# A change to a kernel

A Trainium2 kernel in Tile. Each change is traced through the code before it is run; then its result is given, and at the end why.

## The reference

~~~python
import math
import jax, jax.numpy as jnp
from jax import lax
import numpy as np
D_MODEL = 2048
BATCH = 1
SEQ = 256
DEPTH = 2
MIX_WIDTH = D_MODEL
GLA_HEADS = 8
GLA_DV = (MIX_WIDTH // 2) // GLA_HEADS
GLA_DK = GLA_DV // 2
GLA_GATE_RANK = 16
GLA_GATE_TAU = 16.0
GLA_CHUNK = 64
SB_HEADS = 8
SB_DH = (MIX_WIDTH // 2) // SB_HEADS
SB_BLOCK = 128
D_FF = 4 * D_MODEL
EPS = 1e-6
COL_SIZES = (
    GLA_HEADS * GLA_DK,
    GLA_HEADS * GLA_DK,
    GLA_HEADS * GLA_DV,
    GLA_HEADS * GLA_DV,
    GLA_GATE_RANK,
    SB_HEADS * SB_DH,
    SB_HEADS * SB_DH,
    SB_HEADS * SB_DH,
)
D_IN = sum(COL_SIZES)
COL_SPLITS = tuple(int(v) for v in np.cumsum(COL_SIZES)[:-1])
kernel_name = "hybrid_gla_stickbreaking_parallel_heads"
def rms_norm(x, g):
    xf = x.astype(jnp.float32)
    y = xf * lax.rsqrt(jnp.mean(xf * xf, axis=-1, keepdims=True) + EPS)
    return (y * g.astype(jnp.float32)).astype(x.dtype)
def split_heads(t, n_heads):
    b, s, _ = t.shape
    return t.reshape(b, s, n_heads, -1).transpose(0, 2, 1, 3)
def gla_chunked(q, k, v, log_a):
    b_, h_, t_, dk = q.shape
    dv = v.shape[-1]
    n = t_ // GLA_CHUNK
    f32 = jnp.float32
    q = q.astype(f32).reshape(b_, h_, n, GLA_CHUNK, dk) * (dk ** -0.5)
    k = k.astype(f32).reshape(b_, h_, n, GLA_CHUNK, dk)
    v = v.astype(f32).reshape(b_, h_, n, GLA_CHUNK, dv)
    g = log_a.astype(f32).reshape(b_, h_, n, GLA_CHUNK, dk)
    bcum = jnp.cumsum(g, axis=3)
    b_last = bcum[:, :, :, -1:, :]
    q_e = q * jnp.exp(bcum)
    k_e = k * jnp.exp(-bcum)
    causal = jnp.tril(jnp.ones((GLA_CHUNK, GLA_CHUNK), dtype=bool))
    scores = jnp.einsum('bhncd,bhnsd->bhncs', q_e, k_e)
    scores = jnp.where(causal, scores, 0.0)
    o_intra = jnp.einsum('bhncs,bhnse->bhnce', scores, v)
    k_dec = k * jnp.exp(b_last - bcum)
    u = jnp.einsum('bhncd,bhnce->bhnde', k_dec, v)
    decay = jnp.exp(b_last[:, :, :, 0, :])
    def step(state, inp):
        d, uu = inp
        return d[..., None] * state + uu, state
    s0 = jnp.zeros((b_, h_, dk, dv), f32)
    _, s_prev = lax.scan(step, s0, (jnp.moveaxis(decay, 2, 0), jnp.moveaxis(u, 2, 0)))
    s_prev = jnp.moveaxis(s_prev, 0, 2)
    o_inter = jnp.einsum('bhncd,bhnde->bhnce', q_e, s_prev)
    return (o_intra + o_inter).reshape(b_, h_, t_, dv)
def stick_breaking_attention(q, k, v):
    b_, h_, t_, d = q.shape
    n_blocks = t_ // SB_BLOCK
    qf = q.astype(jnp.float32)
    kf = k.astype(jnp.float32)
    vf = v.astype(jnp.float32)
    scale = 1.0 / math.sqrt(d)
    key_pos = jnp.arange(t_)
    def one_block(i):
        start = i * SB_BLOCK
        qb = lax.dynamic_slice_in_dim(qf, start, SB_BLOCK, axis=2)
        z = jnp.einsum('bhqd,bhkd->bhqk', qb, kf) * scale
        q_pos = start + jnp.arange(SB_BLOCK)
        mask = key_pos[None, :] < q_pos[:, None]
        log_beta = jax.nn.log_sigmoid(z)
        log_1m = jnp.where(mask, jax.nn.log_sigmoid(-z), 0.0)
        suffix = lax.cumsum(log_1m, axis=3, reverse=True) - log_1m
        a = jnp.where(mask, jnp.exp(log_beta + suffix), 0.0)
        return jnp.einsum('bhqk,bhkd->bhqd', a, vf)
    out = lax.map(one_block, jnp.arange(n_blocks))
    return jnp.moveaxis(out, 0, 2).reshape(b_, h_, t_, d)
def hybrid_layer(x, attn_norm, w_in, w_gate_up, b_gate, gla_out_norm,
                 sb_q_norm, sb_k_norm, sb_out_norm, w_o, mlp_norm, w_up, w_down):
    b_, s_, _ = x.shape
    h = rms_norm(x, attn_norm)
    proj = jnp.einsum('bsd,de->bse', h, w_in)
    g_q, g_k, g_v, g_gate, g_lr, s_q, s_k, s_v = jnp.split(proj, COL_SPLITS, axis=-1)
    gate_logits = jnp.einsum('bsr,re->bse', g_lr, w_gate_up) + b_gate
    log_a = jax.nn.log_sigmoid(gate_logits.astype(jnp.float32)) / GLA_GATE_TAU
    o_gla = gla_chunked(split_heads(g_q, GLA_HEADS), split_heads(g_k, GLA_HEADS),
                        split_heads(g_v, GLA_HEADS), split_heads(log_a, GLA_HEADS))
    o_gla = rms_norm(o_gla.transpose(0, 2, 1, 3), gla_out_norm).astype(x.dtype)
    o_gla = o_gla * jax.nn.silu(g_gate.reshape(b_, s_, GLA_HEADS, GLA_DV))
    o_gla = o_gla.reshape(b_, s_, GLA_HEADS * GLA_DV)
    sq = rms_norm(split_heads(s_q, SB_HEADS), sb_q_norm)
    sk = rms_norm(split_heads(s_k, SB_HEADS), sb_k_norm)
    o_sb = stick_breaking_attention(sq, sk, split_heads(s_v, SB_HEADS))
    o_sb = rms_norm(o_sb.transpose(0, 2, 1, 3), sb_out_norm).astype(x.dtype)
    o_sb = o_sb.reshape(b_, s_, SB_HEADS * SB_DH)
    mixed = jnp.concatenate([o_gla, o_sb], axis=-1)
    x = x + jnp.einsum('bse,ed->bsd', mixed, w_o)
    hm = rms_norm(x, mlp_norm)
    up = jnp.square(jax.nn.relu(jnp.einsum('bsd,df->bsf', hm, w_up)))
    return x + jnp.einsum('bsf,fd->bsd', up, w_down)
def setup_inputs(seed: int = 0) -> dict:
    key = jax.random.key(seed)
    ks = jax.random.split(key, 16)
    f32 = jnp.float32
    nrm = lambda k, shape, s: jax.random.normal(k, shape, f32) * s
    gain = lambda k, shape: 1.0 + 0.02 * jax.random.normal(k, shape, f32)
    return {
        "x": jax.random.normal(ks[0], (BATCH, SEQ, D_MODEL), f32),
        "attn_norm": gain(ks[1], (DEPTH, D_MODEL)),
        "w_in": nrm(ks[2], (DEPTH, D_MODEL, D_IN), D_MODEL ** -0.5),
        "w_gate_up": nrm(ks[3], (DEPTH, GLA_GATE_RANK, GLA_HEADS * GLA_DK), GLA_GATE_RANK ** -0.5),
        "b_gate": nrm(ks[4], (DEPTH, GLA_HEADS * GLA_DK), 0.1),
        "gla_out_norm": gain(ks[5], (DEPTH, GLA_DV)),
        "sb_q_norm": gain(ks[6], (DEPTH, SB_DH)),
        "sb_k_norm": gain(ks[7], (DEPTH, SB_DH)),
        "sb_out_norm": gain(ks[8], (DEPTH, SB_DH)),
        "w_o": nrm(ks[9], (DEPTH, MIX_WIDTH, D_MODEL), MIX_WIDTH ** -0.5),
        "mlp_norm": gain(ks[10], (DEPTH, D_MODEL)),
        "w_up": nrm(ks[11], (DEPTH, D_MODEL, D_FF), D_MODEL ** -0.5),
        "w_down": nrm(ks[12], (DEPTH, D_FF, D_MODEL), D_FF ** -0.5),
    }
def reference(x, attn_norm, w_in, w_gate_up, b_gate, gla_out_norm, sb_q_norm,
              sb_k_norm, sb_out_norm, w_o, mlp_norm, w_up, w_down):
    for l in range(DEPTH):
        x = hybrid_layer(x, attn_norm[l], w_in[l], w_gate_up[l], b_gate[l], gla_out_norm[l],
                         sb_q_norm[l], sb_k_norm[l], sb_out_norm[l], w_o[l],
                         mlp_norm[l], w_up[l], w_down[l])
    return x
_drawn_inputs = setup_inputs
def setup_inputs(seed=0):
    import zlib
    import numpy as np
    out = dict(_drawn_inputs(seed))
    spreads = {}
    factors = {'b_gate': 2.973,
     'gla_out_norm': 6.064,
     'sb_q_norm': 7.746,
     'sb_k_norm': 8.0,
     'sb_out_norm': 3.82}
    for name, (base, spread) in spreads.items():
        noise = np.random.default_rng([zlib.crc32(name.encode()), seed]).standard_normal(out[name].shape)
        drawn = base * np.exp(spread * noise) if base else spread * noise
        out[name] = __import__('jax').numpy.asarray(drawn.astype(out[name].dtype))
    for name, factor in factors.items():
        out[name] = (out[name] * factor).astype(out[name].dtype)
    return out
~~~

## The kernel

This version passes the check below. Parts that the changes do not touch are left out, as marked.

~~~python
import heapq
import math
from contextlib import ExitStack, nullcontext
import concourse.bass as bass
import concourse.tile as tile
from concourse import mybir
from concourse._compat import with_exitstack
from concourse.masks import make_identity
F32 = mybir.dt.float32
F32R = mybir.dt.float32r
BF16 = mybir.dt.bfloat16
AF = mybir.ActivationFunctionType
ALU = mybir.AluOpType
AX = mybir.AxisListType
P = 128
EPS = 1e-6
WARM0, WARM1, WARM2, WARM3 = 10, 2, 3, 1
T2 = 5
NORMS = 4
EARLY = 0.0
# ... lines 21 to 41 stand in the diff
KEPT = tuple(i for i in FASTO if i not in FASTO0)
NEAR = {(l, c): 3.5 for l in range(2) for c in (1024, 1280, 1536, 1792, 2048, 2560)}
SOON = (("k", 0),)
ACTS = 17
MM, TR, V2, V1, A2, A1 = 0.227, 0.108, 1.15, 0.61, 1.0, 0.55
LAND, ADD = 7.0, 6.0
RING, LOWS, ADDS, RAWS = 5, 4, 2, 5
NX = {"sxh": len(FASTU), "sx": max(len(FASTD), len(FASTO))}
DEPTH = 2
D = 2048
T = 256
NT = T // P
KT = D // P
DFF = 4 * D
H = 8
DK = 64
DV = 128
CHUNK = 64
RANK = 16
GATE_TAU = 16.0
NEG = -1e30
C_GQ, C_GK, C_GV, C_GG = 0, 512, 1024, 2048
C_LR = 3072
C_SQ, C_SK, C_SV = 3088, 4112, 5136
class Plan:
    GAP = 0.06
    SAME = {"DVE": 0.115, "ACT": 0.06}
    CALM = 0.5
    class Hold:
        def __init__(self, kind):
            self.kind = kind
            self.m = None
            self.left = 0
    class Piece:
        def __init__(self, engine, length, fn, deps, lag):
# ... lines 77 to 88 left out
    def flat(deps):
        out = []
        for d in deps:
            out.extend(Plan.flat(d) if isinstance(d, (list, tuple)) else [d])
# ... lines 93 to 100 left out
    def take(self, kind, piece):
        hold = Plan.Hold(kind)
        piece.takes.append(hold)
        return hold
    def release(self, hold, *pieces):
        for p in Plan.flat(pieces):
            p.frees.append(hold)
            hold.left += 1
    def run(self, stock):
# ... lines 110 to 136 left out
        free = dict.fromkeys(("PE", "SP", "POOL", "DVE", "ACT", "NONE"), 0.0)
        left = {p: len(p.deps) for p in self.pieces}
        at = dict.fromkeys(self.pieces, 0.0)
        ready = {"DVE": [], "ACT": [], "NONE": [], "APART": []}
        pool = {k: list(v) for k, v in stock.items()}
        order, events, count = [], [], 0
# ... lines 143 to 162 left out
        while events:
# ... lines 164 to 174 left out
            for e in free:
# ... lines 176 to 186 left out
                order.append(p)
# ... lines 188 to 207 left out
        assert len(order) == len(self.pieces)
        for p in order:
# ... lines 210 to 230 left out
):
# ... lines 232 to 241 left out
    wpool = ctx.enter_context(tc.tile_pool(name="weights", bufs=3, side="right"))
# ... lines 243 to 246 left out
    def open_scope(space, **want):
# ... lines 248 to 250 left out
        for key, bufs in want.items():
            pools[key] = es.enter_context(
                tc.tile_pool(
                    name=nm(key), bufs=bufs, reuse_waits="tile",
# ... lines 255 to 258 left out
    def act_tile(dt, shape=(P, 4, T)):
        return apool.tile(list(shape), dt, tag="act", name=nm("act"))
# ... lines 261 to 267 left out
    MLP = ("whi5", "dlo", "sxh", "sx", "ts", "raw2")
    MANUAL = {mybir.EngineType.PE, mybir.EngineType.DVE, mybir.EngineType.Activation}
    def tmp(tag, shape, dt=F32, bufs=2):
        pool = pools["att"] if tag in ATT else pools["mlp"] if tag in MLP else tpool
        return pool.tile(list(shape), dt, tag=tag, name=nm(tag), bufs=bufs)
# ... lines 273 to 288 left out
    def new_kdz():
        kdz["t"] = tmp("kdz", [P, 3, 512], bufs=1)
        nc.gpsimd.memset(kdz["t"], 0.0)
    def build_constants(holds):
        for key, shape, dt in (
            ("ident16", (P, P), BF16), ("mask16", (P, P), BF16), ("tri", (P, P), F32R),
            ("nones", (P, P), F32R), ("gmask", (P, CHUNK), F32), ("reset", (P, T), F32),
        ):
            kc[key] = tmp(key, shape, dt, bufs=1)
# ... lines 298 to 306 left out
        tri_f, nones_f = (t2_tile(hold)[:, :P] for hold in holds)
# ... lines 308 to 328 left out
        kc["lrT"] = tmp("lrT", [RANK + 1, T], bufs=1)
# ... lines 330 to 335 left out
    def load_gains(b, srcs, hold=None, queue=nc.sync):
        r = 0
        graw[b] = t2_tile(hold)[: (NA, NB)[b], :P]
        for key, src, n in srcs:
# ... lines 340 to 342 left out
            cols[key] = (b, r, n)
# ... lines 344 to 349 left out
    def gain(key, l, k=0):
        b, r0, n = cols[key]
        c = r0 + l * n + k
        return gcol[b][:, c : c + 1]
    def load_gate_up(l):
        kc["wg"] = tmp("wg", [RANK + 1, 512], bufs=1)
# ... lines 356 to 358 left out
    def load_small(hold):
        load_gains(1, (
            ("sq", sb_q_norm, 1), ("sk", sb_k_norm, 1), ("mlp", mlp_norm, KT),
            ("gla", gla_out_norm, 1), ("so", sb_out_norm, 1),
        ), hold)
    def finish_small():
        turn_gains(1)
        rq, rk = cols["sq"][1], cols["sk"][1]
# ... lines 367 to 375 left out
        for i in range(parts) if which is None else which:
            c = n * 512 + i * w
            nc.sync.dma_start(xb[n][:, :, i * w : (i + 1) * w], xv[:, :, c : c + w])
    clock = [0]
    held = []
    newest = {}
    def after(n, fn):
        held.append((clock[0] + n, fn))
    def tick():
        clock[0] += 1
        due = [h for h in held if h[0] <= clock[0]]
        for h in due:
            held.remove(h)
        with ExitStack() as es:
            for ins in newest.values():
                es.enter_context(tc.issue_after(ins))
            for h in due:
                h[1]()
    def inv_rms_parts(ss, n, width, own=None):
        y, t = own or (stat(n), stat(n))
        def mean():
            nc.vector.tensor_scalar(ss, ss, 1.0 / width, EPS, ALU.mult, ALU.add)
        def root():
            nc.scalar.activation(y, ss, AF.Ln)
            nc.scalar.activation(y, y, AF.Exp, scale=-0.5)
        def step():
            nc.vector.tensor_tensor(t, y, y, ALU.mult)
            nc.vector.scalar_tensor_tensor(t, t, -0.5, ss, ALU.mult, ALU.mult)
            nc.vector.scalar_tensor_tensor(y, t, 1.5, y, ALU.add, ALU.mult)
        return y, (mean, root, step)
    class Operand:
        def __init__(self, key):
            self.key = key
            self.t = {}
# ... lines 410 to 415 stand in the diff
        def parts(self, k):
            t = self.t[k // 2]
            return t[:, k % 2, 0, :], t[:, k % 2, 1, :]
        def both(self, k):
            return self.t[k // 2][:, k % 2].rearrange("p a t -> p (a t)")
    def keeps(op, i):
        return op.key == "hT" or op.key == "mixed" and i in KEPT
# ... lines 423 to 429 stand in the diff
        todo = []
        def sums():
            a11, a21, a12, a22 = (t[:, k, r * P : (r + 1) * P] for k in range(2) for r in range(2))
            n = 4 if keep else 3
            e.append(t2_tile(hold)[:, : n * P].rearrange("p (k c) -> p k c", c=P))
            s = e[0][:, 3, :] if keep else a21
            nc.vector.tensor_tensor(s, a21, a22, ALU.subtract)
            nc.vector.tensor_tensor(e[0][:, 0, :], a11, s, ALU.subtract)
            nc.vector.tensor_tensor(
                e[0][:, 1:3, :], t.rearrange("p k (r c) -> p k r c", c=P)[:, 1],
                e[0][:, :1, :].to_broadcast([P, 2, P]), ALU.subtract,
            )
# ... lines 442 to 448 stand in the diff
                        op.fourth[i] = tmp("sx", [P, 3, 2, P], F32R, bufs=NX["sx"])[:, :1]
                    else:
                        if "t" not in op.fourth:
                            op.fourth["t"] = act_tile(F32R, (P, 4, 2, P))
                        op.fourth[i] = op.fourth["t"][:, f : f + 1]
                    todo.append((op.fourth[i], e[0][:, 3:]))
            if i not in op.t:
                todo.append((op.pair(i), t))
            for d, src in todo:
                nc.scalar.activation(d[:, :, 0, :], src, AF.Copy)
        def low():
            for d, src in todo:
                nc.vector.tensor_tensor(d[:, :, 1, :], src, f32(d[:, :, 0, :]), ALU.subtract)
        return sums, high, low
    def operand_parts(op, n, h2, key, l, place):
        i = 2 * n + h2
        got = []
        def turn():
            pt = place()
            for j in range(2):
                for tt in range(NT):
                    c = (2 * h2 + j) * P
                    nc.tensor.transpose(
                        pt[:, j * T + tt * P : j * T + (tt + 1) * P],
                        xb[n][:, tt, c : c + P], ident,
                    )
            got.extend((pt[:, j * T : (j + 1) * T], gain(key, l, 2 * i + j)) for j in range(2))
        def high():
            d = op.pair(i)
            for j, (src, g) in enumerate(got):
                his.append(
                    nc.scalar.activation(d[:, j, 0, :], src, AF.Copy, scale=g).ins
                )
        def low():
# ... lines 483 to 494 left out
    def norm_operand(op, n, key, l, between=None):
        both = [operand_parts(op, n, h2, key, l, ps_tile) for h2 in range(2)]
        got = None
        for h2, (turn, high, low, scaled) in enumerate(both):
# ... lines 499 to 504 left out
            if i in FASTR:
                k = FASTR.index(i)
                if k % 2 == 0:
                    turned0["t"] = act_tile(F32, (P, 2, 2, T))
# ... lines 509 to 523 left out
    def weight_loads(w2d, r0, c0, kt, width, fine=False, halves=1):
        raw = wpool.tile([P, kt, 2048 // kt], F32, tag="raw", name=nm("raw"))
        src = w2d[r0 : r0 + kt * P, c0 : c0 + width].rearrange("(k p) n -> p k n", p=P)
        step = 1 if fine else kt // halves
        def issue(s):
            nc.sync.dma_start(raw[:, s : s + step, :width], src[:, s : s + step, :])
        return raw, [lambda s=s: issue(s) for s in range(0, kt, step)]
    def weight_parts(w2d, r0, c0, kt, width, fine=False, halves=1, order=lambda k: None,
                     begun=None):
        full = 2048 // kt
        raw, loads = begun or weight_loads(w2d, r0, c0, kt, width, fine, halves)
        for issue in loads:
            issue()
        for s in range(2):
# ... lines 538 to 541 left out
            for q in range(0, hk, step):
                r = raw[:, s * hk + q : s * hk + q + step, :width]
                h = hi[:, q : q + step, :width]
                dep = order(s * hk + q)
# ... lines 546 to 552 left out
    def first_unit(op, w2d, c0, width, hooks, order, ahead):
        acc = [new_bank(m) for m in (5, 7)]
        for i in range(4):
            def prep(i):
                return list(weight_parts(
                    w2d, 4 * i * P, c0, 4, width, halves=2, order=lambda k: order(i, k),
# ... lines 559 to 580 left out
    hT = Operand("hT")
# ... lines 582 to 591 left out
    begun = weight_parts(
        w_in[0], 0, C_GV, 4, 512, fine=True, order=lambda k: his[max(1, k)],
# ... lines 594 to 599 left out
    parts0 = [norm_operand(hT, 0, "attn", 0, begin)]
# ... lines 601 to 603 left out
    def next_x(n):
        load_x(n)
        with tc.issue_after(st["mm"]):
            norm_operand(hT, n, "attn", 0)
# ... lines 608 to 610 left out
        after((3, 5, 6, 7)[n], lambda n=n: norm_squares(n, ssq_first))
    u0 = first_unit(
        hT, w_in[0], C_GV, 512, hooks,
        lambda i, k: his[4 * i + 3], parts0,
    )
    gv0 = act_tile(F32, (P, NT, 512))
# ... lines 617 to 620 left out
    add, aside, take, release = plan.add, plan.aside, plan.take, plan.release
# ... lines 622 to 625 left out
    count = {"load": 0, "high": 0}
# ... lines 627 to 632 left out
        before = got[-DEEP[kind]] if len(got) >= DEEP[kind] else []
# ... lines 634 to 642 left out
    def full_tile():
        return lazy(lambda: act_tile(F32, (P, NT, 512)))
    def combine(dst, a, b, op=ALU.add):
        nc.vector.tensor_tensor(dst, a, b, op)
    def vector(dst, a, b, *deps, op=ALU.add):
        return add("DVE", V1, lambda: combine(dst(), a(), b(), op), *deps)
    def squares(n, ss):
        p = add("ACT", 2 * A1, lambda: norm_squares(n, ss(), hold), x_done[n])
        hold = take("t2", p)
        release(hold, p)
        return p
    def norm_end(ss, *deps):
        box = {}
        def total():
            tot = stat(NT)
            box["rr"], box["parts"] = inv_rms_parts(tot, NT, D)
            nc.vector.tensor_reduce(tot, ss(), AX.X, ALU.add)
            box["parts"][0]()
        a = add("DVE", 0.3, total, *deps)
        b = add("ACT", 0.6, lambda: box["parts"][1](), a)
        box["done"] = add("DVE", 0.4, lambda: box["parts"][2](), b)
        return box
    class Unit:
        def __init__(self, l, kind, q=0, n2=0):
            self.l, self.kind, self.q, self.n2 = l, kind, q, n2
        def at(self, *key):
            return (self.kind, self.q, self.n2) == key
    def unit_order(u):
        for key in ((u.l, u.kind, u.q, u.n2), (u.l, u.kind, u.n2), (u.l, u.kind), (u.kind, u.n2), u.kind):
            if key in UNITS:
                return UNITS[key]
    def seeded(u):
        if u.kind not in ("o", "down"):
            return ()
        for key in ((u.l, u.kind, u.q, u.n2), (u.kind, u.q, u.n2), (u.kind, u.n2), u.kind):
# ... lines 678 to 683 stand in the diff
        return added(u, j) and j in (unit_order(u)[0][0], unit_order(u)[0][-1])
    def step_banks(u, j, is_fast):
        if added(u, j) and not by_columns(u, j):
            return ((2, 4, 3, 8),) * 2
        return ((2, 3), (5, 7), (1, 6), (4,)) if is_fast else ((2, 4), (3, 8))
    def weights(u, i):
        if u.kind == "o":
            src = w_o[u.l][2 * i * P : (2 * i + 2) * P, u.n2 * 1024 : (u.n2 + 1) * 1024]
        elif u.kind == "up":
            c0 = u.q * 2048 + u.n2 * 1024
            src = w_up[u.l][2 * i * P : (2 * i + 2) * P, c0 : c0 + 1024]
        elif u.kind in ROWS:
            c0 = {"iv": C_SV, "ik": C_SK, "qk": C_GQ, "sq": C_SQ}[u.kind]
            src = w_in[u.l + 1][2 * i * P : (2 * i + 2) * P, c0 : c0 + 1024]
        else:
            r0 = u.q * 2048 + 2 * i * P
            src = w_down[u.l][r0 : r0 + 2 * P, u.n2 * 1024 : (u.n2 + 1) * 1024]
        return src.rearrange("(k p) n -> p k n", p=P)
    def raw_tile(kind):
        if kind == "r":
            return tmp("raw2", [P, 2, 1024], bufs=2)
        return wpool.tile([P, 2, 1024], F32, tag="raw", name=nm("raw"))
    def load(u, i):
        box = []
        kind = "r" if count["load"] % RAWS >= 3 else "w"
        count["load"] += 1
        def fn():
            box.append(raw_tile(kind))
            dst, src = box[0], weights(u, i)
            if by_columns(u, i):
                for c in range(2):
                    nc.sync.dma_start(
                        dst[:, c, :].rearrange("p (k n) -> p k n", k=2),
                        src[:, :, c * 512 : (c + 1) * 512],
                    )
            else:
                nc.sync.dma_start(dst, src)
        before, readers = slot(kind)
        piece = add("SP", 2.9, fn, opened["mlp"] if kind == "r" else [], lag=LAND)
        piece.after = before
        return (lambda: box[0]), piece, readers
    def parts(src, readers, deps, n=2, by_dma=False, view=None, cols=None):
        box = {}
        kind = "p"
# ... lines 728 to 735 left out
        before, users = slot(kind)
        def high():
            box["h"] = (
                tmp("whi5", [P, 2, 512], F32R, bufs=1) if kind == "q"
# ... lines 740 to 745 left out
        def negated():
            box["l"] = tmp("dlo", [P, 2, 512], F32R, bufs=ADDS)
# ... lines 748 to 767 left out
    def steps(u, op, j, is_fast, r, ld, readers):
# ... lines 769 to 796 left out
        def first():
            box["13"] = tmp("ts", [P, 2, 512], bufs=1)
# ... lines 799 to 815 left out
            (4, [(blk(1, 1), 0)]),
        ]
    def block_of(n2, m):
        c, tt = divmod((2, 4, 3, 8).index(m), NT)
        return xb[2 * n2 + c][:, tt, :]
    def seed(n2, m):
        def fn():
            banks[m] = new_bank(m)
            nc.scalar.activation(banks[m], block_of(n2, m), AF.Copy)
        return add("ACT", A1, fn, free[m], x_done.get(2 * n2 + (m in (3, 8)), []))
    def product(m, blocks, box, begin, end, on_seed):
        if begin and not on_seed:
            banks[m] = new_bank(m)
        begin = begin and not on_seed
        for i, (a, c) in enumerate(blocks):
            ah, al = a()
            h, lo = box["h"][:, c], box["l"][:, c]
            o = banks[m]
            nc.tensor.matmul(o, ah, h, start=begin and i == 0, stop=False, skip_group_check=on_seed)
            nc.tensor.matmul(o, ah, lo, start=False, stop=False, skip_group_check=on_seed)
            nc.tensor.matmul(o, al, h, start=False, stop=end and i + 1 == len(blocks), skip_group_check=on_seed)
    def bk(m):
        return lambda: banks[m]
    def made(op, i, get, tag, first, *source):
        box, holds = [], []
        is_fast = i in sums_of(op)
        def part(k):
            if not box:
                box.extend(forms(op, i, get(), tag, holds[0] if holds else None))
            box[k]()
        e = add("DVE", 1.05, lambda: part(0), first) if is_fast else first
        b = add(
            "ACT", A1 * (2 if is_fast else 1), lambda: part(1), e,
            opened["mlp"] if is_fast and tag else [],
# ... lines 850 to 855 stand in the diff
        if is_fast:
            holds.append(take("t2", e))
        for hold in (*holds, *source):
            release(hold, low)
        return e, low
    def turned(n, h2, m, op, key, l, tag):
        turn, high, low, scaled = operand_parts(op, n, h2, key, l, lambda: new_bank(m))
        i = 2 * n + h2
        a = add("PE", 4 * TR, turn, x_done[n], free[m])
        if i in sums_of(op):
            box = []
            b = add("ACT", A1, lambda: box.append(scaled(hold=hold)), a)
            hold = take("t2", b)
            free[m] = [b]
            return made(op, i, lambda: box[0], tag, b, hold)[1]
        b = add("ACT", A1, high, a)
        op.holds["t", i] = take("act", b)
        c = add("DVE", 1.0, low, b)
        free[m] = [b, c]
        return c
    def down_tail(u):
        end = u.kind == "down" and u.q == 3 and u.l + 1 == DEPTH
        n2 = u.n2
        x11, x21, x12, x22 = (
            (lambda ap=xb[2 * n2 + c][:, tt, :]: ap) for c in range(2) for tt in range(2)
        )
        box = {}
        def dw():
            return box["w"]
        def copy():
            box["w"] = t2_tile(box["hold"])
            nc.scalar.activation(box["w"], banks[1], AF.Copy)
        def sums(p, seeds):
            if len(seeds) == 4:
# ... lines 890 to 894 left out
                box["hold"] = take("t2", w)
# ... lines 896 to 904 left out
            box["hold"] = take("t2", c)
# ... lines 906 to 910 left out
            if 3 not in seeds and 8 not in seeds:
                right = xb[2 * n2 + 1]
# ... lines 913 to 931 left out
        def store(c, tt):
            if end:
                n = 2 * n2 + c
                nc.sync.dma_start(ov[:, tt, n * 512 : (n + 1) * 512], xb[n][:, tt, :])
        def half(c, p):
            got = []
            for tt, (m, dst) in enumerate((((2, x11), (4, x21)), ((3, x12), (8, x22)))[c]):
                turn = m == 4 and "minus" in box
                before = [box["s"][2 * c + tt]] + [box["s"][3]] * turn if "minus" in box else (
                    box["s"][2 * c + tt] if end and n2 else []
                )
                def fn(m=m, dst=dst, tt=tt, turn=turn):
                    combine(dst(), banks[m], dst(), ALU.subtract if turn else ALU.add)
                    if n2:
# ... lines 946 to 948 left out
                if end and not n2:
                    add("NONE", 0.0, lambda tt=tt: store(c, tt), *got[-2:])
            x_done[2 * n2 + c] = got
        return sums, half, None
    def up_tail(u):
        box = {}
        into = u.kind not in ROWS
        norm = R[u.l]["up"] if into else R[u.l + 1]["in"]
        holds = {}
        def y(h, tt):
            return lambda: box[h][:, tt, :]
        def copy():
            box[0], box[1] = act_tile(F32, (P, NT, 512)), act_tile(F32, (P, NT, 512))
            nc.scalar.activation(box[0][:, 0, :], banks[1], AF.Copy)
        def new_dw():
            box["w"] = t2_tile(box["hold"])
            combine(box["w"], banks[6], box[0][:, 0, :], ALU.subtract)
        def sums(p, seeds):
            c = add("ACT", A1, copy, p[1])
            holds.update((h, take("act", c)) for h in range(2))
            w = add("DVE", V1, new_dw, c, p[6])
            box["hold"] = take("t2", w)
            a = vector(y(1, 0), bk(5), lambda: box["w"], w, p[5])
            b = vector(y(0, 1), bk(7), lambda: box["w"], w, p[7])
            d = vector(y(1, 1), bk(5), y(0, 1), b, p[5])
            release(box["hold"], a, b)
            free.update({1: [c], 6: [w], 5: [a, d], 7: [b]})
            box["s"] = (c, b, a, d)
        def half(h, p):
            box["r", h] = []
            for tt, m in enumerate(((2, 4), (3, 8))[h]):
                minus = ALU.subtract if (h, tt) == (0, 1) else ALU.add
                before = [box["s"][2 * h + tt]] + [box["s"][3]] * ((h, tt) == (0, 1))
                a = vector(y(h, tt), bk(m), y(h, tt), p[m], before, op=minus)
                free[m] = [a]
                def relu(tt=tt):
                    nc.scalar.activation(
                        box[h][:, tt, :], box[h][:, tt, :],
                        AF.Relu if into else AF.Copy, scale=norm["rr"][:, tt : tt + 1],
                    )
                box["r", h].append(add("ACT", A1, relu, a, norm["done"]))
            if not into:
# ... lines 991 to 996 stand in the diff
                    for j in range(2):
                        for tt in range(NT):
                            c = (2 * i + j) * P
                            nc.tensor.transpose(
                                pt[:, j * T + tt * P : j * T + (tt + 1) * P],
                                box[h][:, tt, c : c + P], ident,
                            )
                def square(i=i):
                    box["t", h, i] = t2_tile(box["hold", h, i], (P, 2, T))
                    nc.scalar.activation(
                        box["t", h, i].rearrange("p j t -> p (j t)"),
                        box["p", h, i], AF.Square,
                    )
                a = add("PE", 4 * TR, turn_one, box["r", h], free[m])
                release(holds[h], a)
                sq = add("ACT", A1, square, a, box.get("sq"))
                box["hold", h, i] = take("t2", sq)
                box["sq"] = sq
                free[m] = [sq]
                pair = 4 * u.n2 + 2 * h + i
                done["down", u.q, pair] = made(
                    op, pair, lambda i=i: box["t", h, i], "sx", sq, box["hold", h, i]
                )[1]
        return sums, half, turn
    def big_unit(u, was, tail, after_tail):
        order, quick, _ = unit_order(u)
        op = {"o": mixed, "up": hm, "down": up.get((u.l, u.q)), **dict.fromkeys(ROWS, hN)}[u.kind]
        final = u.kind in ("down", "o") and u.n2 == 1 or u.at("up", 3, 1)
        of_pair, uses = {j: 0 for j in order}, []
        for j in order:
            uses.append(step_banks(u, j, j in quick)[of_pair[j]])
# ... lines 1028 to 1034 stand in the diff
            (box, h, lo, users), prods = next(running[j])
            ready = done.get((u.kind if u.kind not in ROWS else "in", u.q, j))
            for m, blocks in prods:
                begin, end = m not in begun, last_use[m] == k
                begun.add(m)
                on_seed = m in seeded(u)
                if begin and on_seed:
                    seeds[m] = seed(u.n2, m)
                p[m] = add(
                    "PE", 3 * MM * len(blocks),
                    lambda a=(m, blocks, box, begin, end, on_seed): product(*a),
                    h, lo, ready, (seeds[m] if on_seed else free[m]) if begin else [],
                )
                for tile_users in users:
# ... lines 1049 to 1054 stand in the diff
            if k < 2 and was and was.kind == "up":
                after_tail[2](k)
            if k < 2 and was and was.kind == "o":
                n = 2 * was.n2 + k
                for h2 in range(2):
                    done["up", 0, 2 * n + h2] = turned(
                        n, h2, ((5, 7), (1, 6))[k][h2], hm, "mlp", u.l, "sxh"
                    )
            if 0 <= u.l < DEPTH - 1 and k < 2 and (u.at("down", 3, 1) or u.kind == ROWS[0]):
                n = k + 2 * (u.kind == ROWS[0])
                for h2 in range(2):
                    done["in", 0, 2 * n + h2] = turned(
                        n, h2, ((5, 7), (1, 6))[k][h2], hN, "attn", u.l + 1, "sxh"
                    )
            if k == max(last_use[m] for m in (5, 7, 1, 6)):
                tail[0](p, seeds)
            for c, ms in enumerate(((2, 4), (3, 8))):
                if k == max(last_use[m] for m in ms):
                    tail[1](c, p)
    def narrow(l, c0, w, ms):
        from_lr = w % P
        per = 8 if w == 256 else 4
        lds = []
        for i in range(KT // per):
            box = []
            def fn(i=i, box=box):
                box.append(raw_tile("w").rearrange("p a (b n) -> p (a b) n", b=per // 2))
                rows = w_in[l][per * i * P : per * (i + 1) * P]
                nc.sync.dma_start(
                    box[0][:, :, : w - from_lr],
                    rows[:, c0 : c0 + w - from_lr].rearrange("(k p) n -> p k n", p=P),
                )
                if from_lr:
                    nc.sync.dma_start(
# ... lines 1089 to 1110 left out
        for g, (raw, ld, readers) in enumerate(lds):
            for s in range(2):
                box, h, lo, users = parts(
                    lambda s=s, raw=raw: raw[0][:, hk * s : hk * (s + 1), :w],
                    readers, ld, view=view, cols=hk * w,
                )
                for i in range(hk):
                    k = per * g + hk * s + i
                    for tt, m in enumerate(ms):
# ... lines 1120 to 1126 left out
                        if (c0, k % 2) == (C_GG + 512, 1):
                            release(op.holds["t", k // 2], p[tt])
# ... lines 1129 to 1139 left out
    def into_bank(length, fn, *deps):
# ... lines 1141 to 1145 left out
        box["hold"] = take("bank", p)
# ... lines 1147 to 1160 left out
    def norm_tile(key, hold, n):
        tile_ = spool.tile([P, 8], F32, tag=f"{key}{hold.m}", name=nm("st"), bufs=1)
# ... lines 1163 to 1179 left out
    def heads_norm(core, rows, w, *deps):
# ... lines 1181 to 1184 left out
        for i, (row, dep) in enumerate(rows):
            hold = Plan.Hold("t2")
            sq = lazy(lambda hold=hold: t2_tile(hold))
            def square(row=row, sq=sq):
                nc.scalar.activation(sq()[:, :w], row(), AF.Square)
            def total(i=i, sq=sq):
                nc.vector.tensor_reduce(
                    ss()[:, i * nh : (i + 1) * nh],
                    sq()[:, :w].rearrange("p (h d) -> p h d", d=P), AX.X, ALU.add,
# ... lines 1194 to 1228 left out
    def scores(qT, kT, h, *deps):
# ... lines 1230 to 1246 left out
        def begin():
            z["a"], z["b"] = (new_bank(hold.m) for hold in z["holds"])
# ... lines 1249 to 1251 left out
        z["holds"] = [take("bank", first), take("bank", first)]
# ... lines 1253 to 1256 left out
        def absolute():
            a = z["ha"] = tmp("ha", [P, W], bufs=1)
# ... lines 1259 to 1268 left out
        def high():
            z["hh"] = tmp("hh", [P, W], F32R, bufs=1)
            nc.scalar.activation(z["hh"], z["ha"], AF.Copy)
        def low():
            z["hl"] = tmp("hl", [P, W], F32R, bufs=1)
# ... lines 1274 to 1285 left out
        def weigh():
            A = z["hA"] = tmp("hA", [P, W], bufs=1)
# ... lines 1288 to 1297 left out
        for hold in z["holds"]:
# ... lines 1299 to 1326 left out
    def to_operand(op, i, o, gcol, turn_in, *deps, sums=False):
# ... lines 1328 to 1346 left out
        if sums:
            b = add("ACT", 0.68, scaled, a)
            box["hold"] = take("t2", b)
            done_with(hold, b)
            done["o", 0, i] = made(op, i, lambda: box["t"], "sx", b, box["hold"])[1]
            return a
        b = add("ACT", 0.68, high, a)
        op.holds["t", i] = take("act", b)
# ... lines 1355 to 1358 left out
    def attend(l):
# ... lines 1360 to 1374 left out
        small_hold = take("t2", o) if l == 0 else None
# ... lines 1376 to 1379 left out
        spare = [take("t2", consts) for _ in range(2)]
# ... lines 1381 to 1387 left out
        holds = {}
        if l == 0:
# ... lines 1390 to 1393 left out
            def gains():
                nc.vector.tensor_copy(gcol[1], pg()[:, :NB])
                rq, rk = cols["sq"][1], cols["sk"][1]
# ... lines 1397 to 1407 left out
        def copies(dst, ms, p, c, w, hold_key, *deps):
            out, prev = [], []
            for tt, m in enumerate(ms):
# ... lines 1411 to 1414 left out
                if tt == 0 and hold_key:
                    holds[hold_key] = take("act", a)
# ... lines 1417 to 1423 left out
        qT = [lazy(lambda: act_tile(F32)) for _ in range(2)]
        kT = [lazy(lambda: act_tile(F32)) for _ in range(2)]
        turns = {}
        def turn_heads(key, nat, nat_hold, c, w, dst, h0, scale, deps, *more):
            muls = heads_norm(add if key in SOON and l == 0 else core, rows(nat, c, w, deps), w, *more)
            for i in range(0, w // P, 2):
                a, b = heads_turn(nat, c // P + i, dst, h0 + i, scale, muls, R["small"])
                if (key, "hold") not in turns:
                    turns[key, "hold"] = take("act", b)
                elif (key, "prev") in turns:
                    b.deps += turns[key, "prev"]
                turns[key, "prev"] = [b]
                turns[key, h0 + i] = b
                release(nat_hold, a)
        gq = lambda: gqk[:, l : l + 1]
        def keys_queries(g, *more):
            src, ready, hold = natural["ik", g]
            turn_heads(("k", g), src, hold, 0, 512, kT[g], 0, None, ready, *more)
            src, ready, hold = natural["sq", g]
            turn_heads(("q", g), src, hold, 0, 512, qT[g], 0, gq, ready, *more)
        def head_group(g):
            first = {}
            for hp in range(2):
                h = 2 * hp
                vsrc, vready, vhold = natural["iv", g]
# ... lines 1449 to 1451 left out
                for key in ("q", "k"):
                    release(turns[(key, g), "hold"], f)
                a, po, hold = sb_out(A, vsrc, h, e, vready)
                release(vhold, a)
                o = lazy(lambda: tmp("on", [P, 512], bufs=2))
                b, muls = normed(po, hold, o, a, was_used.get(("on", hp), []))
                was_used["on", hp] = [
                    to_operand(mixed, 4 + 2 * g + hp, o, lambda: gain("so", l), into_bank, muls)
# ... lines 1460 to 1477 left out
        def gates(b, *deps):
# ... lines 1479 to 1487 left out
            def logs():
                if b == 0:
                    got["e"] = [tmp("eg", [P, 4, T], bufs=3) for _ in range(3)]
                    got["dec"] = tmp("dec", [P, 4, 4], bufs=1)
# ... lines 1492 to 1526 left out
            box["ha"] = take("t2", c)
# ... lines 1528 to 1530 left out
            box["hc"] = take("t2", c)
# ... lines 1532 to 1549 left out
        def gla_ready(gate_done, *deps):
            src, ready, nat_hold = natural["qk", 0]
            for b in range(2):
# ... lines 1553 to 1555 left out
                def zero(b=b, box=box):
                    z = got["z", b] = act_tile(F32, (P, 2, 2, T))
# ... lines 1558 to 1566 left out
                holds["z", b] = take("act", zp)
# ... lines 1568 to 1570 left out
            src, ready, nat_hold = natural["qk", 1]
            got["ke"], got["kd"] = lazy(lambda: act_tile(F32)), lazy(lambda: tmp("kd", [P, 4, T], bufs=1))
            prev = []
            for b in range(2):
# ... lines 1575 to 1580 left out
                if b == 0:
                    holds["ke"] = take("act", c)
# ... lines 1583 to 1603 left out
        def gla_pair(e, v, vc, *deps):
# ... lines 1605 to 1630 left out
            def carry():
                S = box["S"] = tmp("S", [P, 3, P], bufs=2)
# ... lines 1633 to 1655 left out
            box["hold"] = take("t2", x)
# ... lines 1657 to 1679 left out
            release(holds["z", e // 2], a)
            release(holds["ke"], c)
            if e % 2 == 0:
                ons["t", e // 2] = lazy(lambda: act_tile(F32, (P, 2, 512)))
# ... lines 1684 to 1686 left out
            if e % 2 == 0:
                ons["hold", e // 2] = take("act", b)
# ... lines 1689 to 1691 left out
        def gate(g, y, done_of, hold):
# ... lines 1693 to 1716 left out
            for hp in range(2):
# ... lines 1718 to 1730 left out
                release(ohold, to_operand(
                    mixed, e, o, lambda: gain("gla", l), into((5, 7)[hp]), a, sums=e in FASTO
                ))
        vt = {}
        if l == 0:
            v0 = lazy(lambda: tmp("v4", [P, NT, 512], bufs=2))
# ... lines 1737 to 1749 left out
        for (kind, g), bs in zip(kinds, ms):
            p = narrow(l, c0[kind] + 512 * g, wide.get(kind, 512), bs)
            if kind == "va":
                def low_rank(tt, m):
                    if tt == 0:
                        got["lr"] = tmp("lr", [P, NT, RANK], bufs=1)
# ... lines 1756 to 1762 left out
                vn = lazy(lambda: tmp("v4", [P, NT, 512], bufs=2))
# ... lines 1764 to 1783 left out
            elif kind == "gv":
                vg = lazy(lambda: tmp("v4", [P, NT, 512], bufs=2))
# ... lines 1786 to 1791 left out
            else:
# ... lines 1793 to 1796 left out
                if g == 0:
                    close = add("NONE", 0.0, lambda: open_scope("sbuf", mlp=1), using["att"])
                    opened["mlp"] = [close]
                    for _ in range(4):
                        take("bank", close)
                gate(g, gt, gg, holds["gg", g])
    R = {l: {} for l in range(DEPTH)}
    R["small"] = []
    mixed = hm = None
    up = {}
    before = [add("PE", 12 * MM, None) for _ in range(5)]
# ... lines 1808 to 1810 left out
    for i in range(8):
        hT.holds["t", i] = kept()
    turned_holds = [kept() for _ in range((len(FASTR) + 1) // 2)]
# ... lines 1814 to 1821 left out
    hN = hT
    for k, i in enumerate(FASTR):
        e, done["in", 0, i] = made(hT, i, lambda i=i: turned0[i], "sxh", before[-2])
        release(turned_holds[k // 2], e)
    def run_units(units, was):
        after_tail = None
        for u in units:
            tail = (down_tail if u.kind in ("o", "down") else up_tail)(u)
# ... lines 1830 to 1833 left out
            if u.at("o", 0, 1):
                ss = lazy(new_ssq)
                R[u.l]["up"] = norm_end(ss, [squares(n, ss) for n in range(4)])
            if u.at("down", 3, 1) and u.l + 1 < DEPTH:
                ss = lazy(new_ssq)
                R[u.l + 1]["in"] = norm_end(ss, [squares(n, ss) for n in range(4)])
    run_units([Unit(-1, k) for k in ROWS], None)
    for l in range(DEPTH):
        mixed, hm = Operand("mixed"), Operand("hm")
# ... lines 1843 to 1846 left out
        units = [Unit(l, "o", 0, n2) for n2 in range(2)]
        units += [Unit(l, k, q, n2) for q in range(4) for k in ("up", "down") for n2 in range(2)]
        if l + 1 < DEPTH:
            hN = Operand("hT")
            units += [Unit(l, k) for k in ROWS]
# ... lines 1852 to 1885 left out
~~~

## The check

Each version is built for the chip and then run in the instruction-level simulator with its race detector on. The run must end, and the outputs must be finite and agree with the reference within bounds. A version can fail by a data race, a semaphore race, a deadlock, NaN or inf, wrong values, a read of memory that it has not written, or a refusal by the build. The simulator fills memory that was never written with NaN and refuses most reads of bytes that still belong to an earlier tile. Tile gives a tile its slot at its first write; tiles of one tag take their slots in the order in which the code first writes them, while other ready work may be reordered; a deadlock over slots is found when the kernel is built.

## Change 1, to the kernel above

~~~diff
--- before.py
+++ after.py
@@ -21,21 +21,25 @@
 ROWS = ("iv", "qk", "ik", "sq")
 BIG = ("up", "down") + ROWS
 UNITS = {
-    "up": ([0, 1, 0, 1, 3, 1, 1, 3, 2, 2, 3, 3, 4, 4, 5, 5, 5, 5, 6, 6, 6, 6, 7, 7], (1, 3, 5, 6), (2, 7)),
-    "down": ([0, 1, 0, 1, 3, 1, 1, 3, 2, 2, 3, 3, 4, 4, 5, 5, 5, 5, 6, 6, 6, 6, 7, 7], (1, 3, 5, 6), (2, 7)),
-    "iv": ([0, 0, 1, 3, 1, 2, 2, 1, 1, 3, 4, 4, 5, 5, 5, 6, 5, 6, 6, 6, 7, 7], (1, 5, 6), (2, 7)),
-    "qk": ([0, 1, 1, 1, 0, 3, 1, 3, 3, 2, 4, 2, 3, 4, 5, 4, 4, 5, 5, 5, 6, 6, 6, 6, 7, 7], (1, 3, 4, 5, 6), (2, 7)),
-    "ik": ([0, 1, 1, 1, 0, 3, 1, 3, 3, 2, 4, 2, 3, 4, 5, 4, 4, 5, 5, 5, 6, 6, 6, 6, 7, 7], (1, 3, 4, 5, 6), (2, 7)),
-    "sq": ([0, 1, 1, 1, 0, 3, 1, 3, 3, 2, 4, 2, 3, 4, 5, 4, 4, 5, 5, 5, 6, 6, 6, 6, 7, 7], (1, 3, 4, 5, 6), (2, 7)),
-    (-1, "sq"): ([0, 1, 0, 1, 3, 1, 1, 3, 2, 2, 3, 3, 4, 4, 5, 5, 5, 5, 6, 6, 6, 6, 7, 7], (1, 3, 5, 6), (2, 7)),
-    ("o", 0): ([4, 4, 5, 6, 0, 6, 0, 5, 1, 1, 7, 1, 0, 1, 0, 3, 2, 7, 2, 3], (0, 1), (5, 7)),
-    ("o", 1): ([4, 0, 4, 0, 1, 0, 1, 1, 0, 5, 1, 5, 6, 2, 6, 2, 2, 3, 3, 3, 2, 3, 7, 7], (0, 1, 2, 3), (5, 7)),
-    (1, "o", 0): ([4, 6, 4, 0, 6, 0, 0, 5, 1, 5, 1, 0, 1, 2, 1, 2, 7, 7, 3, 3], (0, 1), (5, 7)),
-    (1, "o", 1): ([4, 0, 4, 0, 1, 1, 0, 0, 1, 5, 1, 6, 2, 5, 6, 2, 3, 2, 3, 3, 2, 3, 7, 7], (0, 1, 2, 3), (5, 7)),
+    ('up', 0): ([0, 1, 0, 1, 3, 1, 1, 3, 2, 2, 3, 3, 4, 4, 5, 5, 5, 5, 6, 6, 6, 6, 7, 7], (1, 3, 5, 6), (2, 7)),
+    ('up', 1): ([0, 1, 0, 1, 3, 1, 1, 3, 2, 2, 3, 3, 4, 4, 5, 5, 5, 5, 6, 6, 6, 6, 7, 7], (1, 3, 5, 6), (2, 7)),
+    ('down', 0): ([0, 1, 0, 1, 3, 1, 1, 3, 2, 2, 3, 3, 4, 4, 5, 5, 5, 5, 6, 6, 6, 6, 7, 7], (1, 3, 5, 6), (2, 7)),
+    ('down', 1): ([1, 0, 0, 1, 3, 1, 1, 3, 2, 7, 2, 3, 7, 5, 3, 5, 5, 7, 5, 7, 6, 6, 6, 4, 6, 4], (1, 3, 5, 6, 7), (2, 4)),
+    (0, 'down', 3, 1): ([0, 1, 0, 1, 3, 1, 1, 3, 2, 2, 3, 3, 4, 4, 5, 5, 5, 5, 6, 6, 6, 6, 7, 7], (1, 3, 5, 6), (2, 7)),
+    'iv': ([0, 0, 1, 3, 1, 2, 2, 1, 1, 3, 4, 4, 5, 5, 5, 6, 5, 6, 6, 6, 7, 7], (1, 5, 6), (2, 7)),
+    'qk': ([0, 1, 1, 1, 0, 3, 1, 3, 3, 2, 4, 2, 3, 4, 5, 4, 4, 5, 5, 5, 6, 6, 6, 6, 7, 7], (1, 3, 4, 5, 6), (2, 7)),
+    'ik': ([0, 1, 1, 1, 0, 3, 1, 3, 3, 2, 4, 2, 3, 4, 5, 4, 4, 5, 5, 5, 6, 6, 6, 6, 7, 7], (1, 3, 4, 5, 6), (2, 7)),
+    'sq': ([0, 1, 1, 1, 0, 3, 1, 3, 3, 2, 4, 2, 3, 4, 5, 4, 4, 5, 5, 5, 6, 6, 6, 6, 7, 7], (1, 3, 4, 5, 6), (2, 7)),
+    (-1, 'sq'): ([0, 1, 0, 1, 3, 1, 1, 3, 2, 2, 3, 3, 4, 4, 5, 5, 5, 5, 6, 6, 6, 6, 7, 7], (1, 3, 5, 6), (2, 7)),
+    ('o', 0): ([4, 4, 5, 6, 0, 6, 0, 5, 1, 1, 7, 1, 0, 1, 0, 3, 2, 7, 2, 3], (0, 1), (5, 7)),
+    ('o', 1): ([4, 0, 4, 0, 1, 0, 1, 1, 0, 5, 1, 5, 6, 2, 6, 2, 2, 3, 3, 3, 2, 3, 7, 7], (0, 1, 2, 3), (5, 7)),
+    (1, 'o', 0): ([4, 6, 4, 0, 6, 0, 0, 5, 1, 5, 1, 0, 1, 2, 1, 2, 7, 7, 3, 3], (0, 1), (5, 7)),
+    (1, 'o', 1): ([4, 0, 4, 0, 1, 1, 0, 0, 1, 5, 1, 6, 2, 5, 6, 2, 3, 2, 3, 3, 2, 3, 7, 7], (0, 1, 2, 3), (5, 7)),
 }
 SEEDED = {("o", 1): (2, 4, 3, 8), "down": (2, 4, 3, 8), (1, "down", 3, 1): ()}
-FASTU = UNITS["up"][1]
-FASTD = UNITS["down"][1]
+LOADS = (0, 1, 2, 3, 7, 5, 6, 4)
+FASTU = UNITS["up", 0][1]
+FASTD = UNITS["down", 0][1]
 FASTR = UNITS["qk"][1]
 FASTO0 = UNITS["o", 0][1]
 FASTO = UNITS["o", 1][1]
@@ -410,6 +414,7 @@
             self.x = {}
             self.fourth = {}
             self.holds = {}
+            self.late = ()
         def pair(self, i):
             self.t[i] = act_tile(F32R, (P, 2, 2, T))
             return self.t[i]
@@ -423,7 +428,7 @@
     def fourth_at(op, i):
         return (KEPT if op.key == "mixed" else FASTR).index(i)
     def sums_of(op):
-        return {"mixed": FASTO, "hT": FASTR, "hm": FASTU, "up": FASTD}[op.key]
+        return {"mixed": FASTO, "hT": FASTR, "hm": FASTU, "up": FASTD}[op.key] + op.late
     def forms(op, i, t, tag, hold):
         keep = keeps(op, i)
         e = []
@@ -442,7 +447,7 @@
         def high():
             if e:
                 f = fourth_at(op, i) if keep else 0
-                op.x[i] = tmp("sx" if f >= NX["sxh"] else tag, [P, 3, 2, P], F32R, bufs=NX["sx" if f >= NX["sxh"] else tag])
+                op.x[i] = act_tile(F32R, (P, 4, 2, P))[:, :3] if i in op.late else tmp("sx" if f >= NX["sxh"] else tag, [P, 3, 2, P], F32R, bufs=NX["sx" if f >= NX["sxh"] else tag])
                 todo.append((op.x[i], e[0][:, :3]))
                 if keep:
                     if f > 3:
@@ -678,6 +683,8 @@
             if key in SEEDED:
                 return SEEDED[key]
         return ()
+    def late(u):
+        return u.kind == "down" and tuple(i for i in unit_order(u)[1] if i not in FASTD)
     def added(u, j):
         return j in unit_order(u)[2]
     def by_columns(u, j):
@@ -850,6 +857,8 @@
         )
         if is_fast and keeps(op, i) and "fourth" not in op.holds:
             op.holds["fourth"] = take("act", b)
+        if i in op.late:
+            op.holds["late", i] = take("act", b)
         if ("t", i) not in op.holds:
             op.holds["t", i] = take("act", b)
         low = add("DVE", 1.1 if is_fast else V1, lambda: part(2), b)
@@ -991,6 +1000,7 @@
                 natural[u.kind, h] = (lambda: box[h]), box["r", h], holds[h]
         def turn(h):
             op = up.setdefault((u.l, u.q), Operand("up"))
+            op.late = late(Unit(u.l, "down", u.q, 1))
             for i, m in enumerate(((5, 7), (1, 6))[h]):
                 def turn_one(i=i, m=m):
                     pt = box["p", h, i] = new_bank(m)
@@ -1028,7 +1038,7 @@
             of_pair[j] += 1
         last_use = {m: k for k, ms in enumerate(uses) for m in ms}
         begun, p, running, seeds = set(), {}, {}, {}
-        raw = {j: load(u, j) for j in (range(8) if u.kind in BIG else dict.fromkeys(order))}
+        raw = {j: load(u, j) for j in (LOADS if late(u) else range(8) if u.kind in BIG else dict.fromkeys(order))}
         for k, j in enumerate(order):
             if j not in running:
                 running[j] = steps(u, op, j, j in quick, *raw[j])
@@ -1049,6 +1059,8 @@
                     tile_users.append(p[m])
                 if final and ("t", j) in op.holds:
                     release(op.holds["t", j], p[m])
+                if m == 6 and ("late", j) in op.holds and u.n2:
+                    release(op.holds["late", j], p[m])
                 last_row = u.kind == ROWS[-1] or u.at("o", 0, 1)
                 if last_row and j in quick and m == 5 and keeps(op, j):
                     release(op.holds["fourth"], p[m])
~~~

### Trace

1. Hunks in order.
 - `UNITS`: the `"up"` and `"down"` keys become `("up", n2)` and `("down", n2)`. `("down", 1)` gets a new order with quick `(1, 3, 5, 6, 7)` and added `(2, 4)`; `(0, 'down', 3, 1)` keeps the old order. `LOADS` is new, and `FASTU` and `FASTD` read the n2 = 0 entries.
 - `Operand.late = ()`, and `sums_of` appends `op.late`.
 - `forms.high` takes `op.x[i]` from the tag `act` for late pairs.
 - New `late(u)`.
 - `made` takes one more `act` hold.
 - `turn` sets `op.late`.
 - `big_unit` loads in `LOADS` order when `late(u)` is true.
 - The late hold is released at bank 6 products when `u.n2` is set.

2. Key lookup. `unit_order` tries `(l, kind, q, n2)`, `(l, kind, n2)`, `(l, kind)`, `(kind, n2)`, `kind`. Up (0,0,0) reaches `("up", 0)`. Down (0,3,1) hits its own key. Down (1,3,1) falls to `("down", 1)`. `FASTD` is (1,3,5,6), as before, so `NX` is unchanged: `len(FASTU)` is 4 and the `sx` maximum is 4. Every key resolves.

3. Visits in the new order. Pair 1 stands at positions 0, 3, 5, 6; pair 3 at 4, 7, 11, 14; pair 7 at 9, 12, 17, 19; pair 5 at 13, 15, 16, 18; pair 6 at 20, 21, 22, 24: four visits each, matching the four entries of `step_banks` for a fast pair. Pairs 0, 2 and 4 have two visits each, matching the two entries of either slow form. Pair 4 is last and added, so `by_columns` holds and its banks are (2,4) then (3,8). `LOADS` is a permutation of 0 to 7. No visit runs past its tuple.

4. Value of `late`. For down n2 = 1, `tuple(i for i in unit_order(u)[1] if i not in FASTD)` gives (7,); for (0,3,1) and for n2 = 0 it gives (); for other kinds it gives False, used only as a truth value. `op.late` receives only a tuple, since `turn` passes a down unit. The concatenation in `sums_of` is tuple plus tuple.

5. Are the act slots enough with one more tile? `ACTS` is 17. In the tail of up (q,1), hm holds 8, up pairs 0 to 3 hold 4 and the two y tiles 2, making 14. Pairs 4 and 5 bring 16, and `release(holds[h], a)` frees y0, leaving 15. Pair 6 brings 16. Pair 7 needs two, `op.holds["late", i]` and `op.holds["t", i]`, in one ACT piece, whose transposes come first and free y1: 15 + 2 = 17. That fits exactly. In `high`, `op.x[i]` is created before `op.pair(i)`, and the holds are taken in the same order. The shape (P,4,2,P) is 1024 elements per partition, the same as (P,4,256).

6. Is the late hold released after the last read? Pair 7 visits (2,3), (5,7), (1,6), (4). The release covers bank 6 only in n2 = 1. Bank 4's printed block is `blk(1,1)`, which comes from the pair tile. Which bank reads which slice of `op.x` is partly in left-out lines; a release after the third visit is consistent with what is printed.

7. What does the pair tile of pair 7 contain? `turn` sets late to (7,), so `made` finds `is_fast` true for pair 7 and `forms` runs `sums`. `keep = keeps(op, i)`, and `keeps` is `op.key == "hT" or op.key == "mixed" and i in KEPT`; for key "up" it is False. Hence `s = e[0][:, 3, :] if keep else a21` makes s the view a21 of t, which is `t[:, 0, 128:256]`. Then `nc.vector.tensor_tensor(s, a21, a22, ALU.subtract)` writes a21 − a22 over a21 in place. This DVE piece is a dependency of the ACT piece `b`.

8. What is then copied? In `high`, `if i not in op.t: todo.append((op.pair(i), t))` copies that modified t, and `low` takes its remainder from the same t. So `op.t[7]`, k = 0, tokens 128 to 255, is a21 − a22, both high and low. With `keep` False no `op.fourth[7]` exists, and the original a21 survives nowhere in `op`.

9. Who reads `op.t[7]`? In down n2 = 1, pair 7 is quick, and the transformed form is what a fast pair wants. In down n2 = 0, the same `up[(l, q)]` operand is used with `("down", 0)`: quick (1,3,5,6), added (2,7). There `steps(u, op, 7, False, ...)` runs pair 7 as a slow pair, on banks (2, 4, 3, 8) with no column split, or by columns, since 7 is the last in the order: (2,4) then (3,8). Banks 4 and 8 take the second token block. The plain product needs a21·b1 + a22·b2.

10. Could the slow path restore a21? The body of `steps` for slow pairs is left out. What is printed: `Operand.parts(k)` and `both(k)` return `self.t[k // 2]` untouched, and `product` multiplies `ah` and `al` with the weight halves. In the kernel before the change, every operand used both fast and slow kept its pair intact: hT always, mixed through `KEPT`. "hm" and "up" pairs were fast in both n2 units or slow in both. Pair 7 of "up" is now the first unkept pair with mixed use. The printed lines supply no compensation, and no hunk touches `steps`.

11. Size of the error. In down n2 = 0, tokens 128 to 255 of output columns 0 to 1023 lose a22·b1 for pair 7. The entries are squared relus, so a22 is not small. This happens for q = 0 to 2 in layer 0 and for all four q in layer 1. In (0, q = 3) late is (), so that one is right. All values stay finite.

12. Remaining places. Pair 7's sums take one further `t2` hold, released by `low` through `for hold in (*holds, *source)`. The F32R act tile is written by an ACT Copy as the other pairs are. The raw rings and the single `ts` buffer see pairs 7, 3 and 5 interleaved more deeply than before; pair 5 runs three visits between pair 7's second and third. The lines that tie `ts` to visits are left out, so a deadlock at build stays possible but not shown. The race detector has nothing new: the in-place write and the copy are ordered by the tile dependency.

13. Weighing. The certain fault on the printed lines is the in-place a21 − a22 in a pair that `("down", 0)` still multiplies plainly; it builds, runs and gives finite but wrong outputs. A build deadlock from the new interleaving ranks second, and a pass would need hidden compensation in `steps`. The forecast is wrong values.

Verdict before the run: it gives wrong values (chance of passing: 12 in 100).

### Result

The version gave wrong values.

~~~text
output 0 (1, 256, 2048): relative error 1.015e-01 (under 2e-2 is asked for); farthest at (0, 175, 547): -0.4369151294231415 for 6.674892902374268
~~~

## Trying a fix

Steps 7 to 9 found it: `keep` is False for late pair 7, so `sums` overwrites a21, which `("down", 0)` multiplies plainly. Token 175 and column 547 lie in the damaged block (128 to 255, 0 to 1023); 1.015e-01 exceeds 2e-2. The act tile's unused fourth slice can hold a21 − a22.

~~~diff
--- before.py
+++ after.py
@@ -425,5 +425,5 @@
             return self.t[k // 2][:, k % 2].rearrange("p a t -> p (a t)")
     def keeps(op, i):
-        return op.key == "hT" or op.key == "mixed" and i in KEPT
+        return op.key == "hT" or op.key == "mixed" and i in KEPT or i in op.late
     def fourth_at(op, i):
         return (KEPT if op.key == "mixed" else FASTR).index(i)
@@ -447,8 +447,13 @@
         def high():
             if e:
-                f = fourth_at(op, i) if keep else 0
-                op.x[i] = act_tile(F32R, (P, 4, 2, P))[:, :3] if i in op.late else tmp("sx" if f >= NX["sxh"] else tag, [P, 3, 2, P], F32R, bufs=NX["sx" if f >= NX["sxh"] else tag])
-                todo.append((op.x[i], e[0][:, :3]))
-                if keep:
+                f = fourth_at(op, i) if keep and i not in op.late else 0
+                if i in op.late:
+                    whole = act_tile(F32R, (P, 4, 2, P))
+                    op.x[i], op.fourth[i] = whole[:, :3], whole[:, 3:]
+                    todo.append((whole, e[0]))
+                else:
+                    op.x[i] = tmp("sx" if f >= NX["sxh"] else tag, [P, 3, 2, P], F32R, bufs=NX["sx" if f >= NX["sxh"] else tag])
+                    todo.append((op.x[i], e[0][:, :3]))
+                if keep and i not in op.late:
                     if f > 3:
                         op.fourth[i] = tmp("sx", [P, 3, 2, P], F32R, bufs=NX["sx"])[:, :1]
@@ -856,5 +861,5 @@
             opened["mlp"] if is_fast and tag else [],
         )
-        if is_fast and keeps(op, i) and "fourth" not in op.holds:
+        if is_fast and keeps(op, i) and i not in op.late and "fourth" not in op.holds:
             op.holds["fourth"] = take("act", b)
         if i in op.late:
~~~

Pair 7 keeps a21 for the plain products, and a21 − a22 uses the fourth slice of the tile already counted, so the act total stays 17. The late hold covers both views, and the shared fourth hold is not taken. The main risk is the left-out body of `steps`: it likely chooses `op.fourth` through `keeps`, but another test there would still read the wrong block. A hidden ring deadlock is less likely, since the failing version ran to its end. Chance of passing: 85 in 100.

The patched version passed the check.

The pass confirms that pair 7 can stay fast in n2 = 1 and plain in n2 = 0; the patched version was not run on a chip. The patch cures the fault and gives up no part of the change. That `steps` picks `op.fourth` through `keeps` was a guess at left-out lines: the pass shows values within bounds, not the test used there. No run tested the three edits apart. The printed lines show no other place to mend.

## Why change 1 failed

The rule comes from the code: a pair for which `keeps` is False must be fast in all units that read it or slow in all of them, because `sums` writes over the source of a fast pair that is not kept. Before the change, one "up" and one "down" entry served both n2 units, which protected these lines. A chip would compute the same wrong products; this is arithmetic, not a checker rule.

The trace in hindsight. The forecast was right. Step 7 decided it, with steps 8 and 9 carrying the overwritten a21 into `('down', 0)`.

Steps 3, 5 and 11 hold on a recount: pair 7 stands at positions 9, 12, 17 and 19; the act tiles reach 17 against `ACTS = 17`; the affected units are q = 0 to 2 in layer 0 and all four in layer 1.

Step 6 (which slice each bank reads), step 10 (no compensation in the slow form) and step 12 (`ts`) rested on left-out lines. The failing run bears out that the slow form does not restore a21, and shows that the deeper interleaving stops neither the build nor the run. The patched version keeps that order, the `LOADS` order and the release at bank 6, and passes with them.

To carry over. When a change makes an operand's block take the transformed product in one consumer while another still takes the plain one, check whether the preparation overwrites the source in place and whether the keep condition covers that operand.
